# A change to a kernel

A Trainium2 kernel in Tile for eight cores. Each change is traced through the code before it is run; then its result is given, and at the end why.

## The inputs

From the reference program:

~~~python
D_MODEL = 1024
BATCH = 1
SEQ = 1024
DEPTH = 2
GRID_W = 64
CTX_LEN = 256
HEAD_DIM = 64
HG_HEADS = 4
HG_DK = 64
HG_DV = 64
HG_CHUNK = 64
GQA_HEADS = 6
GQA_KV_HEADS = 2
NA_HEADS = 6
NA_KH_MAX = 8
NA_KW = 16
ATTN_BLOCK = 128
ROPE_THETA = 10000.0
NORM_EPS = 1e-6
N_MOD = 6
HG_W = HG_HEADS * HG_DV
GQA_W = GQA_HEADS * HEAD_DIM
GQA_KV_W = GQA_KV_HEADS * HEAD_DIM
NA_W = NA_HEADS * HEAD_DIM
MIX_W = HG_W + GQA_W + NA_W
IN_SIZES = (HG_W, HG_W, HG_W, HG_W, HG_W, GQA_W, GQA_KV_W, GQA_KV_W, NA_W, NA_W, NA_W)
IN_W = sum(IN_SIZES)
FFN_HIDDEN = ((8 * D_MODEL + 3 * 256 - 1) // (3 * 256)) * 256
DN_ALPHA = (2 * DEPTH) ** 0.25
DN_BETA = (8 * DEPTH) ** -0.25
kernel_name = 'hybrid_hgrn2_gqa_natten_deepnorm_dit'
_drawn_inputs = setup_float32
def setup_float32(seed: int = 0) -> dict:
    key = jax.random.key(0)
    ks = jax.random.split(key, 17)
    f32 = jnp.float32
    def nrm(k, shape, s):
        return jax.random.normal(k, shape, f32) * s
    return {
        'x': nrm(ks[0], (BATCH, SEQ, D_MODEL), 1.0),
        'c': nrm(ks[1], (BATCH, D_MODEL), 1.0),
        'ctx': nrm(ks[2], (BATCH, CTX_LEN, D_MODEL), 1.0),
        'c_ctx': nrm(ks[3], (D_MODEL,), 1.0),
        'w_ada': nrm(ks[4], (DEPTH, D_MODEL, N_MOD * D_MODEL), 0.5 * D_MODEL ** -0.5),
        'b_ada': nrm(ks[5], (DEPTH, N_MOD * D_MODEL), 0.02),
        'w_in': nrm(ks[6], (DEPTH, D_MODEL, IN_W), D_MODEL ** -0.5),
        'hgrn_lb_logits': nrm(ks[7], (DEPTH, 2, HG_W), 1.0),
        'hgrn_norm': 1.0 + nrm(ks[8], (DEPTH, HG_DV), 0.02),
        'gqa_q_norm': 1.0 + nrm(ks[9], (DEPTH, HEAD_DIM), 0.02),
        'gqa_k_norm': 1.0 + nrm(ks[10], (DEPTH, HEAD_DIM), 0.02),
        'na_rpb': nrm(ks[11], (DEPTH, NA_HEADS, 2 * NA_KH_MAX - 1, 2 * NA_KW - 1), 0.1),
        'w_out': nrm(ks[12], (DEPTH, MIX_W, D_MODEL), DN_BETA * MIX_W ** -0.5),
        'w_ffn_in': nrm(ks[13], (DEPTH, D_MODEL, 2 * FFN_HIDDEN), D_MODEL ** -0.5),
        'w_ffn_out': nrm(ks[14], (DEPTH, FFN_HIDDEN, D_MODEL), DN_BETA * FFN_HIDDEN ** -0.5),
        'ln_g': 1.0 + nrm(ks[15], (DEPTH, 2, D_MODEL), 0.02),
        'ln_b': nrm(ks[16], (DEPTH, 2, D_MODEL), 0.02),
    }
def setup_float32(seed=0):
    import zlib
    import numpy as np
    out = dict(_drawn_inputs(seed))
    spreads = {}
    factors = {'ctx': 6.798,
     'c_ctx': 3.203,
     'b_ada': 5.751,
     'hgrn_lb_logits': 8.0,
     'hgrn_norm': 43.927,
     'gqa_q_norm': 8.0,
     'gqa_k_norm': 8.0,
     'na_rpb': 64.0}
    for name, (base, spread) in spreads.items():
        noise = np.random.default_rng([zlib.crc32(name.encode()), seed]).standard_normal(out[name].shape)
        drawn = base * np.exp(spread * noise) if base else spread * noise
        out[name] = __import__('jax').numpy.asarray(drawn.astype(out[name].dtype))
    for name, factor in factors.items():
        out[name] = (out[name] * factor).astype(out[name].dtype)
    return out
def setup_inputs():
    return {k: jnp.asarray(v).astype(jnp.bfloat16) for k, v in setup_float32(0).items()}
~~~

## The kernel

This version passes the check below. Parts that the changes do not touch are left out, as marked.

~~~python
import math
import ml_dtypes
import numpy as np
import concourse.bass as bass
from concourse import mybir
from concourse.kernels.custom_comms.mesh import tile_mesh_allgather_device, tile_mesh_alltoall_device
F32 = mybir.dt.float32
BF = mybir.dt.bfloat16
AF = mybir.ActivationFunctionType
ALU = mybir.AluOpType
AX = mybir.AxisListType
GROUPS = [list(range(8))]
ALPHA = 4 ** 0.25
EPS = 1e-6
NEG = -30000.0
LV = (1, 2, 4, 8, 16, 32)
AXES = ("core_a", "core_b", "hbm")
def input_shard_spec():
    return {
        "x": (None, AXES, None),
        "ctx": (None, AXES, None),
    }
# ... lines 23 to 26 left out
    namask = np.zeros((8, 128, 640), np.float32)
# ... lines 28 to 51 left out
        for i, mm in enumerate(LV):
# ... lines 53 to 75 left out
    anti = np.zeros((128, 128), np.float32)
# ... lines 77 to 84 left out
def nosync(tc, frm, to):
    tc.add_manual_dep(frm.ins, to.ins.name,
                      mybir.DependencyInfo(mybir.DependencyClass.NoSync, mybir.DependencyReason.DATA), reason="order")
def kernel(tc, ins, outs):
    nc = tc.nc
    V, A, P, T, SY = nc.vector, nc.scalar, nc.gpsimd, nc.tensor, nc.sync
# ... lines 91 to 94 left out
    nam_d = nc.inline_tensor(nam_np, "namask")
# ... lines 96 to 99 left out
    rpad = nc.dram_tensor("rpb_pad", [12, 32 * 128], BF)
    sbv = (pid >= 3) + (pid >= 4) + (pid >= 5)
    from contextlib import ExitStack
    es = ExitStack()
    with es:
        cp = es.enter_context(tc.tile_pool(name="const", bufs=1))
        wp = es.enter_context(tc.tile_pool(name="wts", bufs=1))
        ap = es.enter_context(tc.tile_pool(name="act", bufs=1))
        MP = es.enter_context(tc.tile_pool(name="mix", bufs=1))
        tp2 = es.enter_context(tc.tile_pool(name="at2", bufs=2))
        pm = es.enter_context(tc.tile_pool(name="psm", bufs=1, space=bass.MemoryType.PSUM))
        def phase(name, bufs=1):
            return tc.tile_pool(name=name, bufs=bufs, reuse_waits="tile")
        def mmt(shape=(128, 512), dt=F32, name="mm"):
            return pm.tile(list(shape), dt, name=name, tag="mm", bufs=2)
        def tps(name="T"):
            return pm.tile([128, 8, 128], BF, name=name, tag="T", bufs=1)
        def ztiles(name):
            ts = [pm.tile([128, 3, 160], F32, name=name, tag=t, bufs=1) for t in "SNT"]
            return [ts[f % 3][:, f // 3, :] for f in range(8)]
        def big(name="S"):
            return pm.tile([128, 3, 512], F32, name=name, tag="S", bufs=1)
        def med(name="N"):
            return pm.tile([128, 2, 512], F32, name=name, tag="N", bufs=1)
        A.preload_act_table_set("natural_log_exp_and_others")
        con = cp.tile([128, 5, 128], BF, name="con")
        SY.dma_start(con[:], con_d[:, :, :])
        eyeb, rotm, anti, blk64, ones = [con[:, i, :] for i in range(5)]
        PC = cp.tile([18, 128], BF, name="PC")
# ... lines 129 to 132 left out
        PR = cp.tile([88, 128], BF, name="PR")
        tab = cp.tile([128, 2, 160], F32, name="tab")
        dr = cp.tile([128, 2], F32, name="dirs")
        namask = cp.tile([128, 640], BF, name="namask")
        lvm = cp.tile([128, 4, 64], BF, name="lvm")
        wd = cp.tile([128, 1026], BF, name="wd")
        epst = cp.tile([128, 1], F32, name="epst")
        P.memset(epst[:], EPS)
        xa = ap.tile([128, 8, 160], F32, name="xa")
        mod1 = cp.tile([128, 2, 8, 2], F32, name="mod1")
        mod2 = cp.tile([128, 10, 8, 2], F32, name="mod2")
        mg = cp.tile([128, 8, 10, 2], F32, name="mg")
        sc1 = cp.tile([128, 3, 8, 2], F32, name="sc1")
        sc0 = cp.tile([128, 8, 2], F32, name="sc0")
        par = cp.tile([128, 88], F32, name="par")
        hT = ap.tile([128, 8, 160], BF, name="hT")
        def modc(q, l, ch, f):
            if l == 0 and ch < 2:
                return mod1[:, ch, f, q:q + 1]
            return mod2[:, l * 6 + ch - 2, f, q:q + 1]
        pro = ExitStack()
        pp = pro.enter_context(phase("pro"))
        wa1 = pp.tile([128, 8, 256], BF, name="wa1")
        adv = lambda l, c0, c1: ins["w_ada"][l][:, c0:c1].rearrange("(k p) (r c) -> p k r c", p=128, r=8)[:, :, bass.ds(pid, 1), :]
        SY.dma_start(wa1[:], adv(0, 0, 2048).rearrange("p k o c -> p k (o c)"))
        xt = pp.tile([128, 1024], BF, name="xt")
        xc = pp.tile([32, 1024], BF, name="xc")
# ... lines 160 to 162 left out
        def wdma(dst, src):
            d = SY.dma_start(dst, src)
            if len(hist) > 2:
                tc.add_manual_dep(d.ins, hist[-3].ins.name,
                                  mybir.DependencyInfo(mybir.DependencyClass.Sync, mybir.DependencyReason.DATA), reason="depth")
            hist.append(d)
        def wring(parts, k=8, p=128, dims=512):
            t = wp.tile([128, 4096], BF, name="w", bufs=8)
            tv = t[0:p, 0:k * dims].rearrange("p (k c) -> p k c", k=k)
            for src, c0 in parts:
                n = src.shape[-1]
                for k0 in range(0, k, k // 2):
                    k1 = min(k0 + k // 2, k)
                    wdma(tv[:, k0:k1, c0:c0 + n], src[:, k0:k1])
            return tv
        def win(l):
            w = ins["w_in"][l].rearrange("(k p) c -> p k c", p=128)
            return [wring([(w[:, :, a:b], c0) for a, b, c0 in ps]) for ps in (
                ((256, 768, 0),), ((0, 256, 0), (768, 1024, 256)), ((1664, 1920, 0), (2304, 2560, 256)),
                ((2560, 3072, 0),), ((1024, 1536, 0),), ((1536, 1664, 0), (1920, 2304, 128)))]
# ... lines 183 to 193 left out
        cT = pp.tile([128, 18], F32, name="cT")
        V.tensor_copy(cT[:], pcs[:, :])
        ex = pp.tile([128, 16], F32, name="ex")
        sct = cp.tile([128, 8, 2], BF, name="sct")
# ... lines 198 to 202 left out
        def ada(ws, bias, dst, nm):
# ... lines 204 to 211 left out
            mr = cp.tile([128, n, 2], F32, name=nm)
# ... lines 213 to 217 left out
        xT = pp.tile([128, 8, 160], BF, name="xT")
# ... lines 219 to 226 left out
        for f in range(8):
            for q, (t0, t1) in enumerate(((0, 128), (128, 160))):
# ... lines 229 to 231 left out
                else:
                    A.activation(hT[:, f, t0:t1], xT[:, f, t0:t1], AF.Identity, bias=b_, scale=sc_)
        pps = mmt(dt=BF, shape=(128, 88))
        T.transpose(pps[:, :], PR[:, :], eyeb[0:88, 0:88])
        V.tensor_copy(par[:], pps[:, :])
        P.tensor_scalar(xa[:], xT[:], ALPHA, None, ALU.mult)
        pad = pp.tile([12, 32, 128], BF, name="pad")
        P.memset(pad[:], 0.0)
        A.dma_start(pad[:, 8:23, 48:79], ins["na_rpb"].rearrange("l h a b -> (l h) a b"))
        A.dma_start(rpad[:, :], pad[:].rearrange("h a b -> h (a b)"))
        for t, d in ((tab, tab_d), (wd, wd_d), (lvm, lvm_d), (dr, dir_d), (namask, nam_d)):
            src = d[bass.ds(pid, 1)].rearrange("o p a -> p (o a)")
            tv = t[:]
            if len(tv.shape) == 3:
                tv = tv.rearrange("p a t -> p (a t)")
            A.dma_start(tv, src[:, 0:tv.shape[-1]])
        for l in range(2):
            last = l == 1
            NT = 128 if last else 160
            spans = ((0, 0, 128),) if last else ((0, 0, 128), (1, 128, 160))
            wA, wB, wC, wD, wE, wF = W0 if l == 0 else win(1)
            raw = MP.tile([128, 6, 640], BF, name="nab")
            for j in range(2):
                for h in range(6):
                    base = rpad[l * 6 + h:l * 6 + h + 1, bass.ds((sbv * 2 - pid * 2 + (15 - j)) * 128, 10 * 128)]
                    src = bass.AP(base.tensor, base.offset, [[1, 64], [128, 10], [1, 64]])
                    SY.dma_start(raw[j * 64:(j + 1) * 64, h, :].rearrange("p (a b) -> p a b", a=10), src)
            if l == 0:
                pro.close()
                def late_ada():
                    ws = []
                    for l_, c0, c1, a, b in ((0, 2048, 6144, 0, 512), (1, 0, 6144, 0, 384), (1, 0, 6144, 384, 768)):
                        ws.append(wring([(adv(l_, c0, c1)[:, :, :, a:b].rearrange("p k o c -> p k (o c)"), 0)]))
                        ws[-1] = ws[-1][:, :, 0:b - a]
                    ada(ws, par[:, 78:88], mg[:].rearrange("p r a b -> p r (a b)"), "ada2")
                    V.tensor_copy(mod2[:, 0:4].rearrange("p c (r b) q -> p (c r) b q", r=2), mg[:, :, 0:4, :])
                    V.tensor_copy(mod2[:, 4:10].rearrange("p c f q -> p (c f) q").rearrange("p (r b) q -> p r b q", r=8), mg[:, :, 4:10, :])
                    for i, n in enumerate((2, 5, 8)):
                        V.tensor_scalar(sc1[:, i], mod2[:, n], 1.0, None, ALU.add)
            prm = ap.tile([128, 8], F32, name="prm")
            P.tensor_scalar(prm[:, 0:1], par[:, 74 + l:75 + l], 0.125, None, ALU.mult)
            P.tensor_copy(prm[:, 1:2], par[:, 76 + l:77 + l])
            P.tensor_copy(prm[:, 2:3], par[:, 72 + l:73 + l])
            if last:
                V.tensor_tensor(prm[:, 4:8], par[:, 64:68], par[:, 68:72], ALU.subtract)
                A.activation(prm[:, 4:8], prm[:, 4:8], AF.Exp)
                V.tensor_scalar(prm[:, 4:8], prm[:, 4:8], 1.0, None, ALU.add)
                V.reciprocal(prm[:, 4:8], prm[:, 4:8])
            hs = MP.tile([64, 8, 3, 160], BF, name="hs", tag="snd")
            hr = MP.tile([64, 8, 3, 160], BF, name="hr", tag="rcv")
            sgT = MP.tile([128, 2, 160], BF, name="sgT")
            def proj(ps_ap, w, c0, t0=0, t1=160):
                for k in range(8):
                    T.matmul(ps_ap, w[:, k, c0:c0 + 128], hT[:, k, t0:t1],
                             start=(k == 0), stop=(k == 7))
            def softplus(pz, n, cl, l1):
                V.tensor_scalar(cl.rearrange("p (a t) -> p a t", t=320), pz, -43.0, None, ALU.max)
                A.activation(cl, cl, AF.Exp, scale=-1.0)
                A.activation(l1, cl, AF.Ln, bias=1.0)
                return cl, l1
            def rms_rope(ps, n, scale, tiles, pst, dsts):
                sq, xw, rs, t1, t2 = tiles
                A.activation(sq, ps, AF.Square)
                A.activation(xw, ps, AF.Copy, scale=scale)
                pss, prt = pst
                T.matmul(pss, blk64, sq, start=True, stop=True)
                A.activation(rs, pss, AF.Ln, bias=epst[:])
                T.matmul(prt, rotm, xw, start=True, stop=True)
                A.activation(rs, rs, AF.Exp, scale=-0.5)
                bc = lambda a: tab[:, None, a, :].to_broadcast([128, n, 160])
                v3 = lambda t: t.rearrange("p (a t) -> p a t", a=n)
                V.tensor_tensor(v3(t1), v3(xw), bc(0), ALU.mult)
                V.tensor_tensor(v3(t2), v3(prt), bc(1), ALU.mult)
                V.tensor_tensor(t1, t1, t2, ALU.add)
                for dst, r0, r1, sl in dsts:
                    V.tensor_tensor(dst, v3(t1)[r0:r1, sl, :], v3(rs)[r0:r1, sl, :], ALU.mult)
            hsv = hs[:].rearrange("p (d f h) a t -> p d f h a t", d=2, f=2)
            with phase(f"hg{l}") as hp:
                Fv = med("F")
                for k in range(8):
                    for i in range(4):
                        T.matmul(Fv[:, i // 2, (i % 2) * 160:(i % 2) * 160 + 160], wA[:, k, i * 128:i * 128 + 128], hT[:, k, :],
                                 start=(k == 0 and i % 2 == 0), stop=(k == 7), skip_group_check=True)
                e, l1 = softplus(Fv[:, 0:2, 0:320], 640, hp.tile([128, 640], F32, name="clf")[:], hp.tile([128, 640], F32, name="l1f")[:])
                if last:
                    for i in range(4):
                        A.activation(e[:, i * 160:i * 160 + 160], e[:, i * 160:i * 160 + 160], AF.Ln, bias=1.0, scale=prm[:, 4 + i:5 + i])
                for hh in range(2):
                    pr = slice(hh * 64, hh * 64 + 64)
                    dst = hsv[:, :, :, hh, 1, :]
                    v4 = lambda t: t[pr, :].rearrange("p (d f t) -> p d f t", d=2, f=2)
                    if last:
                        V.tensor_tensor(dst, v4(e), v4(l1), ALU.subtract)
                    else:
                        V.tensor_scalar(dst, v4(l1), -1.0, None, ALU.mult)
                QIv = big("QI")
                for i in range(4):
                    proj(QIv[:, i // 2, (i % 2) * 160:(i % 2) * 160 + 160], wB, i * 128)
                e, l1 = softplus(QIv[:, 0:1, 0:320], 320, hp.tile([128, 320], F32, name="clq")[:], hp.tile([128, 320], F32, name="l1q")[:])
                A.activation(e, l1, AF.Exp, scale=-1.0)
                bd = lambda t: t.rearrange("p (f t) -> p f t", f=2)[:, None].to_broadcast([64, 2, 2, 160])
                for hh in range(2):
                    pr = slice(hh * 64, hh * 64 + 64)
                    A.activation(hsv[:, :, :, hh, 2, :], bd(QIv[pr, 1, 0:320]), AF.Copy)
                    V.tensor_tensor(hsv[:, :, :, hh, 0, :], bd(e[pr, :]), bd(QIv[pr, 0, 0:320]), ALU.mult)
                with tc.manual_schedule(engines={mybir.EngineType.Pool}):
                    tile_mesh_alltoall_device(tc, hr[:].rearrange("p r a t -> p r (a t)"), hs[:].rearrange("p r a t -> p r (a t)"),
                                              replica_groups=GROUPS, stream="hg")
                    kvs = MP.tile([128, 1280], BF, name="kvs")
                    kv = MP.tile([128, 8, 1280], BF, name="kv")
                    qg = MP.tile([128, 6, 160], BF, name="qg")
                    qn = MP.tile([128, 3, 2, 160], BF, name="qn")
                    for t in (qg[0:64, 3:6], qg[64:128, 0:3], qn[0:64, :, 1], qn[64:128, :, 0]):
                        P.memset(t, 0.0)
                    ps = mmt((128, 160))
                    proj(ps[:], wC, 0)
                    rms_rope(ps[:], 1, prm[:, 1:2],
                             [hp.tile([128, 160], d, name="k" + n)[:] for n, d in (("sq", BF), ("xw", BF), ("rs", F32), ("t1", F32), ("t2", F32))],
                             [mmt((128, 160))[:] for _ in range(2)], ((kvs[:, None, 0:160], 0, 128, slice(0, 1)),))
                    kn = mmt((128, 480))
                    for i in range(3):
                        proj(kn[:, i * 160:i * 160 + 160], *((wC, 256), (wC, 384), (wD, 0))[i])
                    V.tensor_copy(kvs[:, 160:640], kn[:])
                    ps = mmt()
                    for w, c0, d0, n in ((wC, 128, 0, 128), (wD, 128, 128, 384)):
                        for k in range(8):
                            T.matmul(ps[:, d0:d0 + n], hT[:, k, 0:128], w[:, k, c0:c0 + n], start=(k == 0), stop=(k == 7))
                    A.activation(kvs[:, 640:1152], ps[:], AF.Copy)
                    ps = mmt((128, 128))
                    for i in range(4):
                        w, c0 = ((wC, 128), (wD, 128), (wD, 256), (wD, 384))[i]
                        proj(ps[:, i * 32:i * 32 + 32], w, c0, 128, 160)
                    V.tensor_copy(kvs[:, 1152:1280], ps[:])
                    tile_mesh_allgather_device(tc, kv[:], kvs[:], "R p f -> S p R f", replica_groups=GROUPS, stream="kv")
                for h in range(0, 6, 2):
                    P.tensor_tensor(raw[:, h:h + 2], raw[:, h:h + 2], namask[:, None, :].to_broadcast([128, 2, 640]), ALU.add)
            ors = MP.tile([64, 8, 160], BF, name="ors", tag="snd")
            orr = MP.tile([64, 8, 160], BF, name="orr", tag="rcv")
            with phase(f"gl{l}") as gp, phase(f"gl2{l}", 2) as gp2:
                X = gp.tile([128, 3, 640], BF, name="X")
                V.tensor_copy(X[0:64, :, 0:256].rearrange("p a (r t) -> p a r t", r=8),
                              hr[:, :, :, 128:160].rearrange("p r a t -> p a r t"))
                V.tensor_copy(X[0:64, :, 256:640].rearrange("p a (r t) -> p a r t", r=3),
                              hr[:, 0:3, :, 0:128].rearrange("p r a t -> p a r t"))
# ... lines 376 to 378 left out
                def tok_major(src):
                    ps = mmt((128, 5, 128), BF)
                    for j in range(5):
                        T.transpose(ps[:, j, :], src[:, j * 128:(j + 1) * 128], eyeb)
                    return ps
                LT = gp.tile([128, 5, 128], BF, name="LT")
                V.tensor_copy(LT[:], tok_major(lf)[:])
                kk = gp.tile([128, 640], BF, name="kk")
                ek = gp.tile([128, 640], F32, name="ek", tag="ek")
                A.activation(ek[:], lf, AF.Exp)
                V.tensor_scalar(kk[:], ek[:], -1.0, 1.0, ALU.mult, ALU.add)
                EA = gp.tile([128, 5, 2, 128], BF, name="EA")
                for j in range(0, 5, 2):
                    n = min(2, 5 - j)
                    ps = mmt((128, n, 2, 128))
                    for i in range(n):
                        T.matmul(ps[:, i], LT[:, j + i, :], wd[:, 0:256], start=True, stop=True)
                    A.activation(EA[:, j:j + n], ps[:], AF.Exp)
                KO = EA[:, :, 1, :]
                V.tensor_tensor(KO, kk[:].rearrange("p (j t) -> p j t", j=5), EA[:, :, 1, :], ALU.mult)
                VT = gp.tile([128, 5, 2, 2, 64], BF, name="VT")
                ps = tok_major(X[:, 2, :])
                for ch in range(2):
                    src = ps[ch * 64:ch * 64 + 64].rearrange("p j (h v) -> p j h v", h=2)
                    V.tensor_copy(VT[0:64, :, ch], src)
                    A.copy(VT[64:128, :, ch], src)
                KT = gp.tile([64, 5, 2, 128], BF, name="KT")
                ps = mmt((128, 5, 128), BF)
                for j in range(5):
                    lastu = T.transpose(ps[:, j, :], KO[:, j, :], eyeb)
                for ch in range(2):
                    (A.copy if ch else V.tensor_copy)(KT[:, :, ch, :], ps[ch * 64:ch * 64 + 64])
                ts = mmt((128, 10))
                for j in range(5):
                    T.matmul(ts[:, j * 2:j * 2 + 2], LT[:, j, :], wd[:, 1024:1026], start=True, stop=True)
                dS = gp.tile([128, 20], F32, name="dS")
                P.memset(dS[:, 0:1], 0.0)
                for dst, src in ((dS[0:64, 1:11], ts[0:64, :]), (dS[0:64, 11:20], ts[64:128, 0:9]),
# ... lines 417 to 419 left out
                US = gp.tile([128, 64, 20], F32, name="US")
                dB = gp.tile([128, 64, 20], F32, name="dB")
                A.copy(dB[:], dS[:, None, :].to_broadcast([128, 64, 20]))
                P.memset(US[:, :, 0:1], 0.0)
                for p0 in range(0, 19, 8):
                    p1 = min(p0 + 8, 19)
                    U = mmt((128, 8, 64))
                    for dd in range(2):
                        for pos in range(p0, p1):
                            c = pos if dd == 0 else (3 - pos if pos < 4 else 23 - pos)
                            hb, j, ch = c // 10, c % 10 // 2, c % 2
                            T.matmul(U[dd * 64:dd * 64 + 64, pos - p0, :], KT[:, j, ch, hb * 64:hb * 64 + 64],
                                     VT[0:64, j, ch, hb, :], start=True, stop=True)
                    A.activation(US[:, :, p0 + 1:p1 + 1], U[:, 0:p1 - p0, :].rearrange("p c v -> p v c"), AF.Copy)
                fl = lambda t: t[:].rearrange("p v c -> p (v c)")
                V.tensor_tensor_scan(fl(US), fl(dB), fl(US), 0.0, ALU.mult, ALU.add)
                TB = gp.tile([64, 20, 64], BF, name="TB", tag="ek")
                SSc = US[:].rearrange("p v c -> p c v")
                A.activation(TB[:, 0:4, :], SSc[64:128, 3::-1, :], AF.Copy, scale=dr[64:128, 0:1])
                A.activation(TB[:, 4:20, :], SSc[64:128, 19:3:-1, :], AF.Copy, scale=dr[64:128, 0:1])
                Sg = gp.tile([128, 20, 64], BF, name="Sg")
                P.memset(Sg[0:64, 10:20], 0.0)
                P.memset(Sg[64:128, 0:10], 0.0)
                for hb in range(2):
                    V.scalar_tensor_tensor(Sg[hb * 64:hb * 64 + 64, hb * 10:hb * 10 + 10], SSc[0:64, hb * 10:hb * 10 + 10, :], dr[0:64, 1:2],
                                           TB[:, hb * 10:hb * 10 + 10, :], ALU.mult, ALU.add)
                QI = EA[:, :, 0, :]
                V.tensor_tensor(QI, X[:, 0, :].rearrange("p (j t) -> p j t", j=5), EA[:, :, 0, :], ALU.mult)
                pqg = big("pqg")
                pst = med("pst")
                for i in range(3):
                    proj(pqg[:, 0, i * 160:i * 160 + 160], *((wE, 256), (wE, 384), (wF, 0))[i])
                qt = [tp2.tile([128, 480], BF, name=n, tag="Pt896")[:] for n in ("qsq", "qxw")]
                qt += [tp2.tile([128, 480], F32, name=n, tag=t, bufs=b)[:] for n, t, b in (("qrs", "PT1280", 1), ("qt1", "Pt1280", 2), ("qt2", "Pt1280", 2))]
                rms_rope(pqg[:, 0, 0:480], 3, prm[:, 0:1], qt, [pst[:, i, 0:480] for i in range(2)],
                         ((qg[0:64, 0:3:2, :], 0, 64, slice(0, 2)), (qg[0:64, 1:2, :], 64, 128, slice(0, 1)),
                          (qg[64:128, 3:6:2, :], 64, 128, slice(1, 3)), (qg[64:128, 4:5, :], 0, 64, slice(2, 3))))
                for i in range(3):
                    proj(pqg[:, 2, i * 160:i * 160 + 160], wF, 128 + i * 128)
                for hh in range(2):
                    A.activation(qn[hh * 64:hh * 64 + 64, :, hh], pqg[hh * 64:hh * 64 + 64, 2, 0:480].rearrange("p (a t) -> p a t", a=3), AF.Copy, scale=0.125)
                for i in range(2):
                    proj(pqg[:, 1, i * 160:i * 160 + 160], wE, i * 128)
                gt = [tp2.tile([128, 320], F32, name=n, tag="Pt896")[:] for n in ("gcl", "gl1")]
                e, l1 = softplus(pqg[:, 1:2, 0:320], 320, *gt)
                A.activation(e, l1, AF.Exp, scale=-1.0)
                V.tensor_tensor(sgT[:].rearrange("p f t -> p (f t)"), e, pqg[:, 1, 0:320], ALU.mult)
                if l == 0:
                    late_ada()
                yT = MP.tile([128, 6, 160], BF, name="yT")
                yh = MP.tile([128, 2, 160], BF, name="yh")
                def first(mm):
                    nosync(tc, mm, lastu)
                VX = MP.tile([128, 4, 256], BF, name="VX", tag="VX")
                P.tensor_copy(VX[:].rearrange("p i (r t) -> p i r t", r=8),
                              kv[:, :, 1152:1280].rearrange("p r (i t) -> p i r t", i=4))
                VC = MP.tile([128, 2, 512], BF, name="VC")
                ps = tps("vc")
                for b in range(2):
                    for i in range(4):
                        first(T.transpose(ps[:, b * 4 + i, :], VX[:, i, b * 128:b * 128 + 128], eyeb))
                A.copy(VC[:], ps[:].rearrange("p (b i) t -> p b (i t)", b=2))
                KW = MP.tile([128, 5, 480], BF, name="KW")
                VW = MP.tile([128, 5, 384], BF, name="VW")
                P.tensor_copy(KW[:], kv[:, bass.ds(sbv, 5), 160:640])
                P.tensor_copy(VW[:], kv[:, bass.ds(sbv, 5), 768:1152])
                Y = MP.tile([128, 12, 64], BF, name="Y")
                sm = MP.tile([128, 3, 12], F32, name="sm")
                def softmax_pv(S, nk, h, alloc, vfun):
                    V.tensor_reduce(sm[:, 0, h:h + 1], S, AX.X, ALU.max, negate=True)
                    Pt = tp2.tile([128, nk], BF, name="Pt", tag=f"Pt{nk}")
                    A.activation(Pt[:, 0:nk], S, AF.Exp, bias=sm[:, 0, h:h + 1], accum_out=sm[:, 1, h:h + 1])
                    PT = tp2.tile([128, nk // 128, 128], BF, name="PT", tag=f"PT{nk}", bufs=1)
                    nb = nk // 128
                    for b0 in range(0, nb, 8):
                        b1 = min(b0 + 8, nb)
                        ps = alloc()
                        for b in range(b0, b1):
                            T.transpose(ps[:, b - b0, :], Pt[:, b * 128:b * 128 + 128], eyeb)
                        if b0 or h % 2:
                            A.copy(PT[:, b0:b1, :], ps[:, 0:b1 - b0, :])
                        else:
                            V.tensor_copy(PT[:, b0:b1, :], ps[:, 0:b1 - b0, :])
                    yps = ps[:, 7, :].bitcast(F32)
                    for b in range(nb):
                        T.matmul(yps, PT[:, b, :], vfun(b), start=(b == 0), stop=(b == nb - 1))
                    V.reciprocal(sm[:, 2, h:h + 1], sm[:, 1, h:h + 1])
                    V.tensor_scalar(Y[:, h, :], yps, sm[:, 2, h:h + 1], None, ALU.mult)
                def gqa_head(h):
                    g = h // 3
                    St = big()
                    q = qg[:, h, 0:128]
                    for b in range(2):
                        first(T.matmul(St[:, b, :], q, kv[:, b * 4:b * 4 + 4, 0:128], start=True, stop=True))
                    T.matmul(St[:, 2, 0:256], q, kv[:, :, 128:160], start=True, stop=True)
                    softmax_pv(St[:].rearrange("p a t -> p (a t)")[:, 0:1280], 1280, h, tps,
                               lambda b: kv[:, b, 640 + g * 64:704 + g * 64] if b < 8 else VC[:, b - 8, g * 64:g * 64 + 64])
                def na_head(h):
                    i = h // 2
                    St = med()
                    S = St[:].rearrange("p a t -> p (a t)")
                    q = qn[:, i, h % 2, 0:128]
                    first(T.matmul(S[:, 0:512], q, KW[:, 0:4, i * 160:i * 160 + 128], start=True, stop=False))
                    T.matmul(S[:, 0:512], anti, raw[:, h, 0:512], start=False, stop=True)
                    T.matmul(S[:, 512:640], q, KW[:, 4, i * 160:i * 160 + 128], start=True, stop=False)
                    T.matmul(S[:, 512:640], anti, raw[:, h, 512:640], start=False, stop=True)
                    T.matmul(S[:, 640:896], q, kv[:, :, 288 + i * 160:320 + i * 160], start=True, stop=True)
                    softmax_pv(S[:, 0:896], 896, 6 + h, tps if h < 3 else (lambda: mmt((128, 8, 128), BF)),
                               lambda b: VW[:, b, h * 64:h * 64 + 64] if b < 5 else VC[:, b - 5, 128 + h * 64:192 + h * 64])
                Yc = MP.tile([32, 768], BF, name="Yc", tag="VX") if not last else None
                def ctx_group(gi):
                    ps = mmt()
                    for j in range(4):
                        h = gi * 4 + j
                        n = h - 6
                        q, c0 = (qg[:, h, 128:160], 128) if h < 6 else (qn[:, n // 2, n % 2, 128:160], 288 + (n // 2) * 160)
                        T.matmul(ps[32 * j:32 * j + 32, 0:256], q, kv[:, :, c0:c0 + 32], start=True, stop=True)
                    cm = tp2.tile([128, 4], F32, name="cm")
                    V.tensor_reduce(cm[:, 0:1], ps[:, 0:256], AX.X, ALU.max, negate=True)
                    pc = tp2.tile([128, 256], BF, name="pc")
                    A.activation(pc[:], ps[:, 0:256], AF.Exp, bias=cm[:, 0:1], accum_out=cm[:, 1:2])
                    V.reciprocal(cm[:, 2:3], cm[:, 1:2])
                    V.tensor_scalar(pc[:], pc[:], cm[:, 2:3], None, ALU.mult)
                    pt = ps[:, 256:384].bitcast(BF).rearrange("p (b t) -> p b t", b=2)
                    for b in range(2):
                        T.transpose(pt[:, b, :], pc[:, b * 128:b * 128 + 128], eyeb)
                    pcT = tp2.tile([128, 2, 128], BF, name="pcT")
                    V.tensor_copy(pcT[:], pt)
                    yc = ps[0:32, 0:256].rearrange("p (a b) -> p a b", b=64)
                    for j in range(4):
                        h = gi * 4 + j
                        v0 = (h // 3) * 64 if h < 6 else 128 + (h - 6) * 64
                        for b in range(2):
                            T.matmul(yc[:, j, :], pcT[:, b, j * 32:j * 32 + 32], VC[:, b, v0:v0 + 64], start=(b == 0), stop=(b == 1))
                    A.copy(Yc[:, gi * 256:gi * 256 + 256], ps[0:32, 0:256])
                def heads(h):
                    gqa_head(h)
                    na_head(h)
                    if h > 2 and not last:
                        ctx_group(h - 3)
                QKs = [(gp2.tile([128, 6, 128], BF, name="QL", bufs=3), gp2.tile([128, 6, 128], BF, name="KL", bufs=3)) for _ in range(5)]
                for j in range(5):
                    cs = slice(j * 128, j * 128 + 128)
                    QL, KL = QKs[j]
                    EL = gp2.tile([128, 6, 128], BF, name="EL")
                    for i0, i1 in ((0, 4), (4, 6)):
                        ps = mmt((128, i1 - i0, 128))
                        T.matmul(ps[:], LT[:, j, :], wd[:, 256 + i0 * 128:256 + i1 * 128], start=True, stop=True)
                        A.activation(EL[:, i0:i1], ps[:], AF.Exp)
                    bq = lambda t: t[:, None, cs].to_broadcast([128, 6, 128])
                    V.tensor_tensor(QL[:], bq(X[:, 0, :]), EL[:], ALU.mult)
                    (P if j else V).tensor_tensor(KL[:], bq(kk[:]), EL[:], ALU.mult)
                for j in range(5):
                    QL, KL = QKs[j]
                    h0 = 1 if last and j < 2 else 0
                    AM = gp2.tile([128, 2, 2, 4, 64], BF, name="AM")
                    for hb in range(h0, 2):
                        pr = slice(hb * 64, hb * 64 + 64)
                        AA = mmt((128, 2, 4, 64))
                        for ch in range(2):
                            tr = slice(ch * 64, ch * 64 + 64)
                            c64 = slice(j * 128 + ch * 64, j * 128 + ch * 64 + 64)
                            for i in range(8):
                                kl, ql = (KL[pr, i, tr], QL[pr, i, tr]) if i < 6 else (kk[pr, c64], X[pr, 0, c64])
                                T.matmul(AA[i % 2 * 64:i % 2 * 64 + 64, ch, i // 2, :], kl, ql, start=True, stop=True)
                        V.tensor_tensor(AM[:, hb], AA[:], lvm[:, None].to_broadcast([128, 2, 4, 64]), ALU.mult)
                    po = mmt((64, 2, 2, 64))
                    for hb in range(h0, 2):
                        for ch in range(2):
                            for p in range(4):
                                T.matmul(po[:, hb, ch], VT[:, j, ch, hb, :], AM[:, hb, ch, p, :], start=(p == 0), stop=False)
                            T.matmul(po[:, hb, ch], Sg[:, hb * 10 + j * 2 + ch, :], QI[:, j, ch * 64:ch * 64 + 64], start=False, stop=True)
                    pv = lambda hb: po[:, hb].rearrange("p c t -> p (c t)")
                    if h0 == 0:
                        if j < 2:
                            A.activation(ors[:, j * 4:j * 4 + 4, 128:160], pv(0).rearrange("p (a b) -> p a b", a=4), AF.Copy)
                        else:
                            A.activation(ors[:, j - 2, 0:128], pv(0), AF.Copy)
                    A.activation(ors[:, 3 + j, 0:128], pv(1), AF.Copy)
                    if j % 2 == 0:
                        heads(j // 2)
                if last:
                    P.memset(ors[:, :, 128:160], 0.0)
            tile_mesh_alltoall_device(tc, orr[:], ors[:], replica_groups=GROUPS, stream="hg")
            for h in range(3, 6):
                heads(h)
            with phase(f"ro{l}") as rp:
                os_ = rp.tile([128, 2, 160], F32, name="os_")
                for hh in range(2):
                    V.tensor_tensor(os_[hh * 64:hh * 64 + 64], orr[:, hh:4:2, :], orr[:, 4 + hh:8:2, :], ALU.add)
                oq = rp.tile([128, 2, 160], BF, name="oq")
                A.activation(oq[:], os_[:], AF.Square)
                rr = rp.tile([128, 2, 160], F32, name="rr")
                ps = mmt((128, 2, 160))
                T.matmul(ps[:], blk64, oq[:], start=True, stop=True)
                A.activation(rr[:], ps[:], AF.Ln, bias=epst[:])
                A.activation(rr[:], rr[:], AF.Exp, scale=-0.5)
                V.tensor_tensor(os_[:], os_[:], rr[:], ALU.mult)
                V.scalar_tensor_tensor(yh[:], os_[:], prm[:, 2:3], sgT[:], ALU.mult, ALU.mult)
# ... lines 619 to 628 left out
            def post_norm(pool, zfun, ni, mch, nl, nsc, nsh, nxt, after=None):
                z = pool.tile([128, 8, 160], F32, name="z")
                zz = pool.tile([128, 8, 2, 160], BF, name="zz")
                u = pool.tile([128, 8, 160], BF, name="u")
                gcol = par[:, l * 16 + ni * 8:l * 16 + ni * 8 + 8]
                bcol = par[:, 32 + l * 16 + ni * 8:32 + l * 16 + ni * 8 + 8]
                if nxt:
                    GB = pool.tile([128, 2, 2, 8], F32, name="GB")
# ... lines 637 to 640 left out
                    ab = pool.tile([128, 2, 8], F32, name="ab")
# ... lines 642 to 644 left out
                def stat(f):
                    T.matmul(st[:, :, 0:NT], ones, zz[:, f, :, 0:NT], start=(f == 0), stop=(f == 7))
# ... lines 647 to 662 left out
                vr = pool.tile([128, 160], F32, name="vr")
                rb = pool.tile([128, 160], BF, name="rb")
# ... lines 665 to 689 left out
            with phase(f"ff{l}") as fp, phase(f"ff2{l}", 2) as fp2:
                zo = ztiles("zo")
                def zout(f):
                    ps = zo[f]
                    fs = slice(f * 128, f * 128 + 128)
                    for i in range(8):
                        k = (i + 2) % 8
                        T.matmul(ps[:, 0:NT], wo[k // 4][:, k % 4, fs], yh[:, k, 0:NT] if k < 2 else yT[:, k - 2, 0:NT],
                                 start=(i == 0), stop=(i == 7))
                    return ps
                wo = [wring([(ins["w_out"][l, 512 * i:512 * i + 512, :].rearrange("(h p) c -> p h c", p=128), 0)], 4, 128, 1024)
                      for i in range(2)]
                def pre_silu(lx):
                    nosync(tc, A.preload_act_table_set("silu_and_others"), lx)
                post_norm(fp, zout, 0, 2, l, 2 * l, 3, True, pre_silu)
                hid = fp.tile([128, 22, 160], BF, name="hid")
                for hc in range(11):
                    wfs = ins["w_ffn_in"][l].rearrange("(k p) c -> p k c", p=128)
                    wf = wring([(wfs[:, :, u * 2816 + hc * 256:u * 2816 + hc * 256 + 256], u * 256) for u in range(2)])
                    for s_ in range(2):
# ... lines 710 to 714 left out
                        sg = fp2.tile([128, 160], F32, name="sg")
# ... lines 716 to 728 left out
                def zffn(f):
                    for k in range(12, 22):
                        T.matmul(zr[f], wos[k // 4][:, k % 4, f * 128:f * 128 + 128], hid[:, k, 0:NT],
                                 start=False, stop=(k == 21), skip_group_check=True)
                    return zr[f]
                if not last:
                    post_norm(fp, zffn, 1, 5, l + 1, 1, 0, True)
                else:
                    z, gcol, bcol = post_norm(fp, zffn, 1, 5, None, None, None, False)
                    fin = fp.tile([128, 8, 128], BF, name="fin")
                    ft = fp.tile([128, 2, 512], BF, name="ft")
                    for i in range(2):
# ... lines 741 to 745 left out
                        fall = MP.tile([128, 8, 512], BF, name=f"fall{i}", tag=("kv", "rcv")[i])
# ... lines 747 to 749 left out
~~~

## The check

Each version is built for the chip and then run in the instruction-level simulator with its race detector on. The run must end, and the outputs must be finite and agree with the reference within bounds. A version can fail by a data race, a semaphore race, a deadlock, NaN or inf, wrong values, a read of memory that it has not written, or a refusal by the build. The simulator fills memory that was never written with NaN and refuses most reads of bytes that still belong to an earlier tile. Tile gives a tile its slot at its first write; tiles of one tag take their slots in the order in which the code first writes them, while other ready work may be reordered; a deadlock over slots is found when the kernel is built.

## Change 1, to the kernel above

~~~diff
--- before.py
+++ after.py
@@ -280,18 +280,24 @@
             hs = MP.tile([64, 8, 3, 160], BF, name="hs", tag="snd")
             hr = MP.tile([64, 8, 3, 160], BF, name="hr", tag="rcv")
             sgT = MP.tile([128, 2, 160], BF, name="sgT")
-            def proj(ps_ap, w, c0, t0=0, t1=160):
+            def proj(ps_ap, w, c0, t0=0, t1=160, aft=None):
                 for k in range(8):
-                    T.matmul(ps_ap, w[:, k, c0:c0 + 128], hT[:, k, t0:t1],
-                             start=(k == 0), stop=(k == 7))
+                    mm = T.matmul(ps_ap, w[:, k, c0:c0 + 128], hT[:, k, t0:t1],
+                                  start=(k == 0), stop=(k == 7))
+                    if aft is not None:
+                        aft(mm)
+            def first(mm):
+                nosync(tc, mm, lastu)
             def softplus(pz, n, cl, l1):
                 V.tensor_scalar(cl.rearrange("p (a t) -> p a t", t=320), pz, -43.0, None, ALU.max)
                 A.activation(cl, cl, AF.Exp, scale=-1.0)
                 A.activation(l1, cl, AF.Ln, bias=1.0)
                 return cl, l1
-            def rms_rope(ps, n, scale, tiles, pst, dsts):
+            def rms_rope(ps, n, scale, tiles, pst, dsts, aft=None):
                 sq, xw, rs, t1, t2 = tiles
-                A.activation(sq, ps, AF.Square)
+                i0 = A.activation(sq, ps, AF.Square)
+                if aft is not None:
+                    nosync(tc, i0, aft)
                 A.activation(xw, ps, AF.Copy, scale=scale)
                 pss, prt = pst
                 T.matmul(pss, blk64, sq, start=True, stop=True)
@@ -305,6 +311,10 @@
                 V.tensor_tensor(t1, t1, t2, ALU.add)
                 for dst, r0, r1, sl in dsts:
                     V.tensor_tensor(dst, v3(t1)[r0:r1, sl, :], v3(rs)[r0:r1, sl, :], ALU.mult)
+            qg = MP.tile([128, 6, 160], BF, name="qg")
+            qn = MP.tile([128, 3, 2, 160], BF, name="qn")
+            for t in (qg[0:64, 3:6], qg[64:128, 0:3], qn[0:64, :, 1], qn[64:128, :, 0]):
+                P.memset(t, 0.0)
             hsv = hs[:].rearrange("p (d f h) a t -> p d f h a t", d=2, f=2)
             with phase(f"hg{l}") as hp:
                 Fv = med("F")
@@ -339,10 +349,6 @@
                                               replica_groups=GROUPS, stream="hg")
                     kvs = MP.tile([128, 1280], BF, name="kvs")
                     kv = MP.tile([128, 8, 1280], BF, name="kv")
-                    qg = MP.tile([128, 6, 160], BF, name="qg")
-                    qn = MP.tile([128, 3, 2, 160], BF, name="qn")
-                    for t in (qg[0:64, 3:6], qg[64:128, 0:3], qn[0:64, :, 1], qn[64:128, :, 0]):
-                        P.memset(t, 0.0)
                     ps = mmt((128, 160))
                     proj(ps[:], wC, 0)
                     rms_rope(ps[:], 1, prm[:, 1:2],
@@ -363,10 +369,8 @@
                         proj(ps[:, i * 32:i * 32 + 32], w, c0, 128, 160)
                     V.tensor_copy(kvs[:, 1152:1280], ps[:])
                     tile_mesh_allgather_device(tc, kv[:], kvs[:], "R p f -> S p R f", replica_groups=GROUPS, stream="kv")
-                for h in range(0, 6, 2):
-                    P.tensor_tensor(raw[:, h:h + 2], raw[:, h:h + 2], namask[:, None, :].to_broadcast([128, 2, 640]), ALU.add)
             ors = MP.tile([64, 8, 160], BF, name="ors", tag="snd")
-            orr = MP.tile([64, 8, 160], BF, name="orr", tag="rcv")
+            orr = MP.tile([64, 8, 160], BF, name="orr")
             with phase(f"gl{l}") as gp, phase(f"gl2{l}", 2) as gp2:
                 X = gp.tile([128, 3, 640], BF, name="X")
                 V.tensor_copy(X[0:64, :, 0:256].rearrange("p a (r t) -> p a r t", r=8),
@@ -407,7 +411,7 @@
                 for j in range(5):
                     lastu = T.transpose(ps[:, j, :], KO[:, j, :], eyeb)
                 for ch in range(2):
-                    (A.copy if ch else V.tensor_copy)(KT[:, :, ch, :], ps[ch * 64:ch * 64 + 64])
+                    lastc = (A.copy if ch else V.tensor_copy)(KT[:, :, ch, :], ps[ch * 64:ch * 64 + 64])
                 ts = mmt((128, 10))
                 for j in range(5):
                     T.matmul(ts[:, j * 2:j * 2 + 2], LT[:, j, :], wd[:, 1024:1026], start=True, stop=True)
@@ -448,18 +452,18 @@
                 pqg = big("pqg")
                 pst = med("pst")
                 for i in range(3):
-                    proj(pqg[:, 0, i * 160:i * 160 + 160], *((wE, 256), (wE, 384), (wF, 0))[i])
+                    proj(pqg[:, 0, i * 160:i * 160 + 160], aft=first, *((wE, 256), (wE, 384), (wF, 0))[i])
                 qt = [tp2.tile([128, 480], BF, name=n, tag="Pt896")[:] for n in ("qsq", "qxw")]
                 qt += [tp2.tile([128, 480], F32, name=n, tag=t, bufs=b)[:] for n, t, b in (("qrs", "PT1280", 1), ("qt1", "Pt1280", 2), ("qt2", "Pt1280", 2))]
                 rms_rope(pqg[:, 0, 0:480], 3, prm[:, 0:1], qt, [pst[:, i, 0:480] for i in range(2)],
                          ((qg[0:64, 0:3:2, :], 0, 64, slice(0, 2)), (qg[0:64, 1:2, :], 64, 128, slice(0, 1)),
-                          (qg[64:128, 3:6:2, :], 64, 128, slice(1, 3)), (qg[64:128, 4:5, :], 0, 64, slice(2, 3))))
+                          (qg[64:128, 3:6:2, :], 64, 128, slice(1, 3)), (qg[64:128, 4:5, :], 0, 64, slice(2, 3))), lastc)
                 for i in range(3):
-                    proj(pqg[:, 2, i * 160:i * 160 + 160], wF, 128 + i * 128)
+                    proj(pqg[:, 2, i * 160:i * 160 + 160], wF, 128 + i * 128, aft=first)
                 for hh in range(2):
                     A.activation(qn[hh * 64:hh * 64 + 64, :, hh], pqg[hh * 64:hh * 64 + 64, 2, 0:480].rearrange("p (a t) -> p a t", a=3), AF.Copy, scale=0.125)
                 for i in range(2):
-                    proj(pqg[:, 1, i * 160:i * 160 + 160], wE, i * 128)
+                    proj(pqg[:, 1, i * 160:i * 160 + 160], wE, i * 128, aft=first)
                 gt = [tp2.tile([128, 320], F32, name=n, tag="Pt896")[:] for n in ("gcl", "gl1")]
                 e, l1 = softplus(pqg[:, 1:2, 0:320], 320, *gt)
                 A.activation(e, l1, AF.Exp, scale=-1.0)
@@ -468,8 +472,8 @@
                     late_ada()
                 yT = MP.tile([128, 6, 160], BF, name="yT")
                 yh = MP.tile([128, 2, 160], BF, name="yh")
-                def first(mm):
-                    nosync(tc, mm, lastu)
+                KW = MP.tile([128, 5, 480], BF, name="KW")
+                P.tensor_copy(KW[:], kv[:, bass.ds(sbv, 5), 160:640])
                 VX = MP.tile([128, 4, 256], BF, name="VX", tag="VX")
                 P.tensor_copy(VX[:].rearrange("p i (r t) -> p i r t", r=8),
                               kv[:, :, 1152:1280].rearrange("p r (i t) -> p i r t", i=4))
@@ -479,9 +483,7 @@
                     for i in range(4):
                         first(T.transpose(ps[:, b * 4 + i, :], VX[:, i, b * 128:b * 128 + 128], eyeb))
                 A.copy(VC[:], ps[:].rearrange("p (b i) t -> p b (i t)", b=2))
-                KW = MP.tile([128, 5, 480], BF, name="KW")
                 VW = MP.tile([128, 5, 384], BF, name="VW")
-                P.tensor_copy(KW[:], kv[:, bass.ds(sbv, 5), 160:640])
                 P.tensor_copy(VW[:], kv[:, bass.ds(sbv, 5), 768:1152])
                 Y = MP.tile([128, 12, 64], BF, name="Y")
                 sm = MP.tile([128, 3, 12], F32, name="sm")
@@ -520,9 +522,11 @@
                     S = St[:].rearrange("p a t -> p (a t)")
                     q = qn[:, i, h % 2, 0:128]
                     first(T.matmul(S[:, 0:512], q, KW[:, 0:4, i * 160:i * 160 + 128], start=True, stop=False))
-                    T.matmul(S[:, 0:512], anti, raw[:, h, 0:512], start=False, stop=True)
+                    T.matmul(S[:, 0:512], anti, raw[:, h, 0:512], start=False, stop=False)
+                    T.matmul(S[:, 0:512], anti, namask[:, 0:512], start=False, stop=True)
                     T.matmul(S[:, 512:640], q, KW[:, 4, i * 160:i * 160 + 128], start=True, stop=False)
-                    T.matmul(S[:, 512:640], anti, raw[:, h, 512:640], start=False, stop=True)
+                    T.matmul(S[:, 512:640], anti, raw[:, h, 512:640], start=False, stop=False)
+                    T.matmul(S[:, 512:640], anti, namask[:, 512:640], start=False, stop=True)
                     T.matmul(S[:, 640:896], q, kv[:, :, 288 + i * 160:320 + i * 160], start=True, stop=True)
                     softmax_pv(S[:, 0:896], 896, 6 + h, tps if h < 3 else (lambda: mmt((128, 8, 128), BF)),
                                lambda b: VW[:, b, h * 64:h * 64 + 64] if b < 5 else VC[:, b - 5, 128 + h * 64:192 + h * 64])
@@ -557,7 +561,7 @@
                     na_head(h)
                     if h > 2 and not last:
                         ctx_group(h - 3)
-                QKs = [(gp2.tile([128, 6, 128], BF, name="QL", bufs=3), gp2.tile([128, 6, 128], BF, name="KL", bufs=3)) for _ in range(5)]
+                QKs = [(gp2.tile([128, 6, 128], BF, name="QL", bufs=2), gp2.tile([128, 6, 128], BF, name="KL", bufs=3)) for _ in range(5)]
                 for j in range(5):
                     cs = slice(j * 128, j * 128 + 128)
                     QL, KL = QKs[j]
~~~

### Trace

1. Hunks in diff order.
   - `proj` gains `aft`. `first` moves up. `rms_rope` gains `aft`.
   - `qg` and `qn` and their four Pool memsets move ahead of the `hg{l}` phase, out of the `manual_schedule` block.
   - The Pool add of `namask` into `raw` goes away.
   - `orr` leaves tag "rcv" and gets its own: 8·160·2 = 2560 bytes per partition in MP.
   - `lastc` names the KT copy.
   - Three `proj` calls pass `aft=first`, and the q `rms_rope` passes `lastc`.
   - `KW` and its copy move ahead of `VX`.
   - `na_head` adds two matmuls of `anti` with `namask` into tag N.
   - `QL` goes from `bufs=3` to `bufs=2`; `KL` stays at 3.

2. Names and order edges. `first` reads `lastu` when called. Its calls all come after `lastu = T.transpose(ps[:, j, :], KO[:, j, :], eyeb)`, and the two `proj` uses in the hg phase pass no `aft`. The call `proj(..., aft=first, *(...)[i])` is legal Python: the unpacked pair fills `w` and `c0`. `nosync(tc, mm, lastu)` places `mm` behind `lastu`, as the existing uses do. `lastc` ends as the ch=1 value, an `A.copy`, on the same engine as `i0`. Could the edges form a cycle? `lastu` and `lastc` need KO and the "mm" tile of KT; neither needs `pqg`. No cycle comes from these edges.

3. `qg` and `qn`. The zeroed quarters are `qg[0:64, 3:6]`, `qg[64:128, 0:3]`, `qn[0:64, :, 1]`, `qn[64:128, :, 0]`. The later writes fill `qg[0:64, 0:3]`, `qg[64:128, 3:6]` and the other `qn` halves, so the whole tiles are still written before `gqa_head` reads them. In layer 1 the memset waits for layer 0's heads, which precede that point in the program and need nothing from layer 1. This one is clean.

4. `orr`. The old tag made it wait for `hr`; now it has its own bytes, and the second all-to-all writes it before `os_` reads it. The growth is 2560 bytes, set against a 6·128·2 = 1536-byte saving from QL. The total cannot be formed from the printed lines.

5. The mask. Before, `raw` held bias plus mask and one matmul gave `antiᵀ·(raw+mask)`. Now two matmuls give the sum in fp32. Does the flag order hold? For S[:, 0:512]: start=True on q·KW, False on raw, False with stop on namask. For S[:, 512:640] the same three, then `S[:, 640:896]` with start=True in the same bank, after that group is complete. The Trainium skill's page on PSUM says a first matmul clears the bits of the bank and leaves the data, so columns 512:640 keep their sum. `namask` is bf16 [128, 640] in SBUF, loaded by `A.dma_start(tv, ...)`, legal as a moving operand. The value matches apart from rounding at the mask's magnitude.

6. `KW` moved earlier. It reads `kv[:, bass.ds(sbv, 5), 160:640]`, written by the all-gather, and Tile tracks that dependency. Only the Pool order of KW against VX changes.

7. `QL` with two slots. Question: can five QL tiles pass through two slots, when their readers are in a later loop? List the tiles of the first loop, per j:
   - two "mm" tiles, call them a(j) and b(j), from `ps = mmt((128, i1 - i0, 128))`, tag "mm", `bufs=2`;
   - one `EL`, from pool gp2, made by `phase(f"gl2{l}", 2)`, so two slots;
   - one QL and one KL. Both multiplications read EL(j).

   The second loop for j=0 writes `AA = mmt((128, 2, 4, 64))`, also tag "mm", and its matmuls are the readers of QL(0) and KL(0). In layer 0 `h0` is 0, so both hb trips run.

8. The order on tag "mm": tiles of one tag are first written in the code's order. So AA of j=0 gets its slot only after a(0), b(0), ... a(4), b(4) have each taken theirs, ten tiles. Two slots mean that AA(0) needs a(4) to have been released, which needs `A.activation(EL[:, i0:i1], ps[:], AF.Exp)` of j=4 to have run.

9. First with three QL slots, the passing code:
   - QL(0), QL(1), QL(2) get slots at once.
   - EL(2) needs EL(0) released: QL(0), KL(0) done. EL(3) needs EL(1) released: QL(1), KL(1) done. EL(4) needs EL(2) released: QL(2), KL(2) done; both have a third slot.
   - So EL(4) is written, a(4) and b(4) are released, and AA(0) runs. QL(0) is then freed and QL(3) follows.

   QL(3) and QL(4) wait for AA tiles, but nothing ahead of AA(0) waits for them. Three is exactly enough.

10. Now with two slots:
   - j=0: a(0), b(0), EL(0), QL(0) slot 0, KL(0).
   - j=1: EL(1), QL(1) slot 1, KL(1).
   - j=2: EL(2) takes EL(0)'s slot. QL(2) needs QL(0) released, so `V.tensor_tensor(QL[:], bq(X[:, 0, :]), EL[:], ALU.mult)` of j=2 waits for the AA(0) matmuls. KL(2) can run, on its third slot.
   - j=3: EL(3) takes EL(1)'s slot. QL(3) waits behind QL(2).
   - j=4: a(4) and b(4) are written into the two "mm" slots freed by the EL(3) activations. EL(4) needs EL(2) released, and EL(2) still has the unfinished reader QL(2).
   - AA(0): both "mm" slots hold a(4) and b(4), whose only readers are the EL(4) activations.

11. The cycle in one line: AA(0) waits for a(4) to be freed; that waits for EL(4); that for EL(2); that for the QL(2) product; that for QL(0) to be freed; and that for AA(0). Can reordering break it? Other ready work cannot free any of these: each link is a slot of a fixed tag with a fixed order of first writes. Could AA(0) be written before a(4)? Not under the order of one tag. Could V skip the QL(2) product? EL(2) would still have a pending reader. KL's third slot does not help, because EL(2) needs both readers done.

12. Does `heads(0)`, or any other "mm" user between the loops, alter this? `heads` is called after `po` of j=0, so later in the order. The "mm" tiles ahead of a(0) (`U`, `ts` and the KT tile among them) are read by work that does not depend on QL. `ada`, which `late_ada` calls, is partly left out, but `late_ada` precedes this code. The `reuse_waits="tile"` argument concerns the phase pools; nothing printed suggests that it adds slots.

13. Weighing. The mask, the memsets, KW, `orr` and the order edges trace through without a fault. The QL slots make a closed wait on every schedule in layer 0, and since slots are assigned at build, the build is where it should appear, before any simulated value. A refusal for lack of SBUF would be met first only if MP's net growth passed the limit, which nothing suggests. The forecast is a deadlock over slots of QL, EL and "mm".

Verdict before the run: it deadlocks (chance of passing: 4 in 100).

### Result

The version deadlocked.

~~~text
concourse.bass_interp.DeadlockException: Deadlock detected!
Tile prm_2719 (needed by I-2723, InstTensorTensor from kernel.py::276) is waiting for a slot of tag 'prm' (without tag= or offset=, a tile's tag is its name) of pool 'act' (bufs=1); all of that tag's slots are held by prm_287.
Tile qg_2730 (needed by I-2732, InstMemset from kernel.py::317) is waiting for a slot of tag 'qg' (without tag= or offset=, a tile's tag is its name) of pool 'mix' (bufs=1); all of that tag's slots are held by qg_294.
Tile qn_2731 (needed by I-2734, InstMemset from kernel.py::317) is waiting for a slot of tag 'qn' (without tag= or offset=, a tile's tag is its name) of pool 'mix' (bufs=1); all of that tag's slots are held by qn_295.
Tile KL_864 (needed by I-902, InstTensorTensor from kernel.py::575) is waiting for a slot of tag 'KL' (without tag= or offset=, a tile's tag is its name) of pool 'gl20' (bufs=3); all of that tag's slots are held by KL_858, KL_860, KL_862.
Tile mm_913 (needed by I-914, InstMatmult from kernel.py::588) is waiting for a slot of tag 'mm' (without tag= or offset=, a tile's tag is its name) of pool 'psm' (bufs=2); all of that tag's slots are held by mm_904, mm_907.
Tile QL_861 (needed by I-892, InstTensorTensor from kernel.py::574) is waiting for a slot of tag 'QL' (without tag= or offset=, a tile's tag is its name) of pool 'gl20' (bufs=2); all of that tag's slots are held by QL_857, QL_859.
Tile EL_903 (needed by I-906, InstActivation from kernel.py::572) is waiting for a slot of tag 'EL' (without tag= or offset=, a tile's tag is its name) of pool 'gl20' (bufs=2); all of that tag's slots are held by EL_885, EL_894.
Tile w_2158 (needed by I-2159, InstDMACopy from kernel.py::164) is waiting for a slot of tag 'w' (without tag= or offset=, a tile's tag is its name) of pool 'wts' (bufs=8); all of that tag's slots are held by w_1717, w_1720, w_1888, w_1933, w_1978, w_2023, w_2068, w_2113.
[cut]
~~~

## Trying a fix

Steps 10 and 11 found this fault. QL_861 waits while QL_857 and QL_859 hold tag 'QL' (bufs=2); EL_903 waits on EL_885 and EL_894; mm_913 waits on mm_904 and mm_907. A repair has to supply QL(2) its own slot: three, as step 9 counts.

~~~diff
--- before.py
+++ after.py
@@ -562,5 +562,5 @@
                     if h > 2 and not last:
                         ctx_group(h - 3)
-                QKs = [(gp2.tile([128, 6, 128], BF, name="QL", bufs=2), gp2.tile([128, 6, 128], BF, name="KL", bufs=3)) for _ in range(5)]
+                QKs = [(gp2.tile([128, 6, 128], BF, name="QL", bufs=3), gp2.tile([128, 6, 128], BF, name="KL", bufs=3)) for _ in range(5)]
                 for j in range(5):
                     cs = slice(j * 128, j * 128 + 128)
~~~

With three slots QL(2) is written before any AA tile, so EL(2) is released, EL(4) is written, and the "mm" slots come free for AA(0). The risk is space: the patch takes back 1536 bytes per partition while `orr` keeps its own 2560, and the total cannot be formed from the printed lines. The QL cut may have been made to pay for `orr`, so a refusal for SBUF is the main doubt. Chance of passing: 62 in 100.

The patched version was refused by the build.

~~~text
ValueError: Not enough space for pool "gl20" with 16 kb per partition, max_allocated=0 in MemoryType.SB. There was 14.71875 kb per partition left
Pool allocated at kernel.py:374
~~~

### A second try, on top of the first

The first fault was rightly named, but the patch fell short on space: the build now refuses pool "gl20". At 2 bytes per element a QL, KL or EL slot takes 1536 bytes per partition and an AM slot 2048. Three QL, three KL, two EL and two AM give 4608 + 4608 + 3072 + 4096 = 16384, the message's 16 kb, against 14.71875 kb left. The shortfall is 1312 bytes; `orr` leaving tag "rcv" took 2560, and the cut of QL had covered it. A repair has to find 1312 bytes inside the pool or give up the separate `orr`. QL, KL and EL have no slot to spare by step 9. AM has: its product of one j is read by the `po` matmuls of that same j, so one slot suffices and frees 2048.

~~~diff
--- before.py
+++ after.py
@@ -577,5 +577,5 @@
                     QL, KL = QKs[j]
                     h0 = 1 if last and j < 2 else 0
-                    AM = gp2.tile([128, 2, 2, 4, 64], BF, name="AM")
+                    AM = gp2.tile([128, 2, 2, 4, 64], BF, name="AM", bufs=1)
                     for hb in range(h0, 2):
                         pr = slice(hb * 64, hb * 64 + 64)
~~~

The pool shrinks to 14336 bytes, 14 kb, under 14.71875. The new wait is AM(j+1) on the `po` matmuls of j; these need only AM(j), VT, Sg, QI and an "mm" slot whose earlier holders are released by AM(j) or by work before it, so no cycle closes. What remains is a later pool short of space or a fault in the moved lines that never reached simulation; the failing version had at least been traced into layer 1. Chance of passing: 85 in 100.

The patched version passed the check.

The run agrees with the 1312-byte count and confirms that one AM slot holds at `bufs=1`; no run tested that hunk alone, and the patched version was not run on a chip. It cures the deadlock and the refusal that the first patch met. It gives up the QL cut and the overlap of AM of j+1 with `po` of j. "has to supply QL(2) its own slot" is too strong: merging the loops per j would also serve, and by the count of step 10 so would a third EL slot with QL at two, since EL(4) would then need only EL(1) released. No run tested the third EL slot. So is "inside the pool": bytes freed in `gp` would count too.

## Why change 1 failed

The rule that decides the case comes from the check's statement: tiles of one tag take slots in the code's order, so no `AA` tile can pass the first loop's "mm" tiles. Before the change, `bufs=3` on `QL` protected these lines.

The first try met a limit that the changed version kept within: its pool "gl20" takes 14848 bytes, under the 15072 left. Pools that are open together share the bytes of a partition, and a pool takes the sum over its tags of slots times the largest tile. Before the change `orr` shared its bytes with `hr`, which left room for three QL slots. With `orr` on its own tag, the third slot fits once another tag gives one up.

On a chip. The build stops while the instructions are being ordered, so no program exists and nothing reaches a chip.

The trace in hindsight. The forecast was right, and steps 7 to 11 decided it. One detail is false: step 2 counts two `proj` uses in the hg phase, but the code has four (into `QIv`, the K tile, `kn` and the last `ps`); none passes `aft`, so its conclusion stands. Step 9's three slots hold for the two loops as they stand, and the patched version passes with them. The 2560 and 1536 bytes of step 4 recount. Step 12 rested partly on left-out lines (`ada`) and on `reuse_waits="tile"` being harmless; no run names either as a cause. Step 13 was right that space did not stop the change as written; the QL cut had paid for `orr`, and only with the third slot back did the build refuse the pool. The patched version keeps `orr` on its own tag and passes.

To carry over. When a change lowers `bufs` on a tag whose tiles are all written in one loop and read in the next, walk the slots of every other tag that either loop uses, here above all "mm" and EL. Check that the first reader's tile is not ordered behind a write that waits for that reader. Before giving the slot back, find what its bytes were spent on, and sum the pool.
